# A change to a kernel

A Trainium2 kernel in raw Bass. Each change is traced through the code before it is run; then its result is given, and at the end why.

## The inputs

From the reference program:

~~~python
D_MODEL = 1024
BATCH = 1
SEQ = 1024
DEPTH = 1
D_MIX = 2 * D_MODEL
GLA_HEADS = 4
GLA_DV = D_MIX // 2
GLA_DK = GLA_DV // 2
GLA_HEAD_K = GLA_DK // GLA_HEADS
GLA_HEAD_V = GLA_DV // GLA_HEADS
GLA_GATE_RANK = 16
GLA_GATE_TAU = 16.0
GLA_CHUNK = 64
SSD_DINNER = D_MIX - GLA_DV
SSD_HEADDIM = 64
SSD_HEADS = SSD_DINNER // SSD_HEADDIM
SSD_GROUPS = 2
SSD_HPG = SSD_HEADS // SSD_GROUPS
SSD_STATE = 64
SSD_CONV = 4
SSD_CHUNK = 64
SSD_CONV_DIM = SSD_DINNER + 2 * SSD_GROUPS * SSD_STATE
IN_SIZES = (GLA_DK, GLA_DK, GLA_DV, GLA_DV, GLA_GATE_RANK, SSD_DINNER, SSD_CONV_DIM, SSD_HEADS)
D_IN_PROJ = GLA_DK * 2 + GLA_DV * 2 + GLA_GATE_RANK + SSD_DINNER + SSD_CONV_DIM + SSD_HEADS
MEM_LEN = 256
MEM_HEADS = 4
MEM_HEAD_DIM = D_MODEL // MEM_HEADS
PEER_HEADS = 8
PEER_N_KEYS = 128
PEER_EXPERTS = PEER_N_KEYS * PEER_N_KEYS
PEER_KEY_DIM = 128
PEER_HALF = PEER_KEY_DIM // 2
PEER_TOPK = 16
PEER_BLOCK = 64
DEEPNORM_ALPHA = (2.0 * DEPTH) ** 0.25
LN_EPS = 1e-5
~~~

The reference program's inputs, by name, type and shape:

~~~text
x: float32 [1, 1024, 1024]
mem: float32 [1, 256, 1024]
w_in: float32 [1, 1024, 5408]
gla_wg2: float32 [1, 16, 512]
gla_bg: float32 [1, 512]
gla_norm_g: float32 [1, 256]
ssd_conv_w: float32 [1, 4, 1280]
ssd_conv_b: float32 [1, 1280]
ssd_dt_bias: float32 [1, 16]
ssd_a_log: float32 [1, 16]
ssd_d: float32 [1, 16]
ssd_norm_g: float32 [1, 1024]
w_out: float32 [1, 2048, 1024]
ln1_g: float32 [1, 1024]
ln1_b: float32 [1, 1024]
ca_wq: float32 [1, 1024, 1024]
ca_wk: float32 [1, 1024, 1024]
ca_wv: float32 [1, 1024, 1024]
ca_wo: float32 [1, 1024, 1024]
ln2_g: float32 [1, 1024]
ln2_b: float32 [1, 1024]
peer_wq: float32 [1, 1024, 1024]
peer_keys: float32 [1, 2, 128, 64]
peer_u: float32 [1, 16384, 1024]
peer_v: float32 [1, 16384, 1024]
ln3_g: float32 [1, 1024]
ln3_b: float32 [1, 1024]
~~~

## The kernel

This version passes the check below. Parts that the changes do not touch are left out, as marked.

~~~python
from contextlib import ExitStack
import math
import concourse.bass as bass
from concourse import mybir
F32 = mybir.dt.float32
F32R = mybir.dt.float32r
U32 = mybir.dt.uint32
BF16 = mybir.dt.bfloat16
ALU = mybir.AluOpType
ACT = mybir.ActivationFunctionType
AX = mybir.AxisListType.X
P = 128
SEQ = 1024
D = 1024
TILES = SEQ // P
KC = D // P
MEM = 256
HEADS_CA = 4
MEM_SCALE = (D // HEADS_CA) ** -0.5
PHEADS = 8
NKEYS = 128
TOPK = 16
# ... lines 23 to 32 stand in the diff
ALPHA = 2.0 ** 0.25
LN_EPS = 1e-5
LEAST = -3.0e38
GLA_BLOCKS = 4
GATE_TAU = 16.0
Q_SCALE = P ** -0.5
RANK = 16
LOWS = 64
DT_ROW = 32
HEADS_SSD = 16
XBC_BLOCKS = 10
CONV = 4
KINDS = 6
LEVELS = 7
RMS_EPS = 1e-6
MIX_STEPS = 5
W_SOON = 10
BANDS = ((0, 2, 16), (2, 2, 8), (4, 4, 4), (8, 8, 2))
CELLS = sum(rows * width for _, rows, width in BANDS)
FIRST_HEADS = 3
CHUNKS = 40
GATES_CHUNK = 39
FRONT_STAGES = 58
FRONTS_AT = 20
SPAN = 45
STAGE_SLOTS = 45
CHUNK_SLOTS = 43
VALUES_AT = 1
KEEP_AT = STAGE_SLOTS + CHUNK_SLOTS + 1
STAGE_AT = {0: 0, 2: 1, 13: 10, 14: 11, 16: 13, 17: 14, 18: 15, 20: 16, 31: 25, 33: 26, 34: 27, 35: 28, 36: 29, 38: 30,
            40: 31, 51: 40, 53: 41, 54: 42, 56: 44, **{4 + q: 2 + q for q in range(8)}, **{22 + q: 17 + q for q in range(8)},
            **{42 + q: 32 + q for q in range(8)}}
GATHERED = 6
DENSE = TILES - GATHERED
DT = DENSE * P
KEPT = 6
HALF_KEYS = NKEYS // 2
TOKENS = 8
GROUPS = DT // TOKENS
GROUP_TICKS = GROUPS
HALF_TICKS = GROUP_TICKS + 2 * HALF_KEYS
SPREAD_PACE = 2
HALF_UNITS = SPREAD_PACE * GROUP_TICKS + 2 * HALF_KEYS
STREAM = 3
WEIGHED = 3
WT_STEPS = 3
NEAR_AT = 8
TAIL_STEPS = 4
def allocators(nc, ctx):
    def sb(name, shape, dt):
        return ctx.enter_context(nc.sbuf_tensor(name, shape, dt))
    def psum(name, shape, dt):
        return ctx.enter_context(nc.psum_tensor(name, shape, dt))
    def sem(name):
        return ctx.enter_context(nc.semaphore(name))
    return sb, psum, sem
ARENA = 10768
ARENA2 = 8320
ARENA3 = 4096
WIDTH = GLA_BLOCKS * P
def rounded(nc, name, shape):
    with nc.sbuf_tensor(name, shape, F32R) as twin:
        return twin
def carved(arena, widths):
    starts = [sum(widths[:i]) for i in range(len(widths))]
    return [arena[:, at:at + width] for at, width in zip(starts, widths)]
def shared_memory(nc, sb, sem):
    return dict(x_r=rounded(nc, "x_parts", [P, 2, KC, SEQ]), tables_r=rounded(nc, "tables_rounded", [P, 2 * KC * D]),
                tables=sb("memory_tables", [P, 2, KC, D], F32),
                arena_r=rounded(nc, "arena_rounded", [P, ARENA]), arena=sb("arena", [P, ARENA], F32),
                nat_r=rounded(nc, "w_nat_high", [P, 2, KC, 512]), arena2=sb("arena2", [P, ARENA2], F32),
                arena3_r=rounded(nc, "arena3_rounded", [P, ARENA3]), arena3=sb("arena3", [P, ARENA3], F32),
                far=sb("far_rows", [P, U_RING - U_NEAR + V_RING - V_NEAR, D], F32), ident=sb("ident", [P, P], F32), wv_loaded=sem("wv_loaded"), wo_loaded=sem("wo_loaded"), h1_loaded=sem("h1_loaded"))
def memory_views(shared):
    arena, arena2 = shared["arena"], shared["arena2"]
    split = "p (k n) -> p k n"
    big = arena2[:, 0:KC * D].rearrange(split, k=KC)
    return dict(mem_sb=arena[:, 0:KC * MEM].rearrange(split, k=KC), valuesT=[shared["arena3"][:, at + c * MEM:at + (c + 1) * MEM] for at, n in ((0, 6), (7 * WIDTH, 2)) for c in range(n)],
                wk=arena[:, KC * MEM:KC * MEM + KC * D].rearrange(split, k=KC), wq=big, wv=big, wqT=big,
# ... lines 112 to 118 stand in the diff
def level_views(shared):
    expo, q_lv, k_lv = (x.rearrange("p (l u) -> p l u", l=LEVELS) for x in carved(shared["arena"], (LEVELS * WIDTH,) * 3))
    qkb, ends, b_last = carved(shared["arena3"], (3 * WIDTH, 4 * WIDTH, 2 * GLA_BLOCKS))
    q_in, k_end, exp_b, exp_end = carved(ends, (WIDTH,) * 4)
    return dict(expo=expo, q_lv=q_lv, k_lv=k_lv, qkb=qkb.rearrange("p (w u) -> p w u", w=3), ends=ends, q_in=q_in, k_end=k_end,
                exp_b=exp_b, exp_end=exp_end, b_last=b_last.rearrange("p (s h) -> p s h", s=2))
def level_pairs(x, lv):
    return x.rearrange("p (n two m) -> p n two m", two=2, m=1 << lv)
def level_exponents(dve, lev):
    for lv in range(LEVELS):
        b, e = level_pairs(lev["qkb"][:, 2, :], lv), level_pairs(lev["expo"][:, lv, :], lv)
        m = 1 << lv
        ref = b[:, :, 0, m - 1:m].to_broadcast([P, WIDTH // (2 * m), m])
        dve.tensor_tensor(e[:, :, 0, :], ref, b[:, :, 0, :], ALU.subtract)
        dve.tensor_tensor(e[:, :, 1, :], b[:, :, 1, :], ref, ALU.subtract)
    b = lev["qkb"][:, 2, :].rearrange("p (h u) -> p h u", u=P)
    return dve.tensor_tensor(lev["exp_end"].rearrange("p (h u) -> p h u", u=P),
                             b[:, :, P - 1:P].to_broadcast([P, GLA_BLOCKS, P]), b, ALU.subtract)
def level_exponentials(act, lev, s):
    flat = lev["expo"].rearrange("p l u -> p (l u)")
    act.activation(flat, flat, ACT.Exp)
    act.activation(lev["exp_end"], lev["exp_end"], ACT.Exp)
    act.activation(lev["exp_b"], lev["qkb"][:, 2, :], ACT.Exp)
    return act.activation(lev["b_last"][:, s, :], lev["qkb"][:, 2, :].rearrange("p (h u) -> p h u", u=P)[:, :, P - 1], ACT.Exp)
def level_products(dve, lev):
    q, k = lev["qkb"][:, 0, :], lev["qkb"][:, 1, :]
    for lv in range(LEVELS):
        e = level_pairs(lev["expo"][:, lv, :], lv)
        dve.tensor_tensor(level_pairs(lev["q_lv"][:, lv, :], lv)[:, :, 1, :], level_pairs(q, lv)[:, :, 1, :],
                          e[:, :, 1, :], ALU.mult)
        dve.tensor_tensor(level_pairs(lev["k_lv"][:, lv, :], lv)[:, :, 0, :], level_pairs(k, lv)[:, :, 0, :],
                          e[:, :, 0, :], ALU.mult)
    dve.tensor_tensor(lev["q_in"], q, lev["exp_b"], ALU.mult)
    return dve.tensor_tensor(lev["k_end"], k, lev["exp_end"], ALU.mult)
def load_levels(sp, lev, scanT_dram, t, loaded):
    for w, b0 in enumerate((0, GLA_BLOCKS, 2 * GLA_BLOCKS + XBC_BLOCKS)):
        sp.dma_start(lev["qkb"][:, w, :].rearrange("p (b u) -> p b u", u=P),
                     scanT_dram[b0:b0 + GLA_BLOCKS, :, bass.ts(t, P)].rearrange("b p u -> p b u")).then_inc(loaded, 16)
def project_inputs(nc, a, scanT_dram, nat_dram, csT_dram, scalars, masks, shared):
    with ExitStack() as ctx:
        sb, psum, sem = allocators(nc, ctx)
        lev = level_views(shared)
        x_h, x_l = shared["x_r"][:, 0], shared["x_r"][:, 1]
        split = "p (k n) -> p k n"
        PARTS = (KC * P,) * 6
        w_tr = [x.rearrange(split, k=KC) for x in carved(shared["arena"], PARTS)[0:2]]
        rounded_parts = [x.rearrange(split, k=KC) for x in carved(shared["arena_r"], PARTS)]
        w_tr_h, w_tr_l = rounded_parts[2:4], rounded_parts[4:6]
        w_low, *tails = carved(shared["arena"], PARTS + (KC * LOWS, SEQ + CONV - 1, SEQ + CONV - 1, SEQ, SEQ))[6:]
        w_low = w_low.rearrange(split, k=KC)
        padded, conv = tails[0:2], tails[2:4]
        stage = [sb(f"stage{i}", [P, SEQ], F32) for i in range(2)]
        w_nat_flat = shared["arena3"][:, :]
        w_nat = w_nat_flat.rearrange(split, k=KC)
        w_nat_h = [shared["nat_r"][:, i] for i in range(2)]
        w_nat_l = [sb(f"w_nat_low{i}", [P, KC, 512], F32R) for i in range(2)]
        wg2 = sb("wg2", [RANK, GLA_BLOCKS * P], F32)
        small_cols = sb("small_cols", [P, GLA_BLOCKS + 5 * XBC_BLOCKS], F32)
        small_rows = sb("small_rows", [P, 2, HEADS_SSD], F32)
        tri = sb("tri1", [P, P], F32)
        ident = shared["ident"]
        ones = sb("ones1", [P, P], F32)
        early = w_nat_flat
        carry = early[:, 0:SEQ]
        low = early[0:RANK, SEQ:2 * SEQ]
        dt_rows = slice(DT_ROW, DT_ROW + HEADS_SSD)
        dt_low = early[dt_rows, SEQ:2 * SEQ]
        w_low_pair = w_nat_h[1][:, :, 0:2 * LOWS]
        w_low_h, w_low_l = w_low_pair[:, :, 0:LOWS], w_low_pair[:, :, LOWS:2 * LOWS]
        dt_tmp = sb("dt_tmp", [P, 3, TILES * HEADS_SSD], F32)
        a_neg = sb("a_neg", [P, HEADS_SSD], F32)
        a_all = sb("a_all", [P, TILES * HEADS_SSD], F32)
        group = [psum(f"group{i}", [P, 1024], F32) for i in range(4)]
        low_ps, dt_ps = group[2], group[3]
        x_raw = [early[:, i * SEQ:(i + 1) * SEQ] for i in range(4)] + [t[:, :] for t in stage + conv]
        given = sem("given1")
        x_loaded = [sem(f"x_loaded{i}") for i in range(KC)]
        w_low_loaded, w_low_split, low_made = sem("w_low_loaded"), sem("w_low_split"), sem("low_made")
        x_cut, x_split, tr_split, nat_split = sem("x_cut"), sem("x_split"), sem("tr_split"), sem("nat_split")
        tr_loaded = [sem(f"tr_loaded{i}") for i in range(2)]
# ... lines 199 to 590 left out
def mix_tokens(nc, a, scanT_dram, nat_dram, csT_dram, scalars, masks, h1_dram, shared, first_stage_done):
    with ExitStack() as ctx:
        sb, psum, sem = allocators(nc, ctx)
# ... lines 594 to 596 left out
        mem_sb, wk, wq, wv, keys_far, keys_near = (views[x] for x in ("mem_sb", "wk", "wq", "wv", "keys_far", "keys_near"))
# ... lines 598 to 674 left out
        with nc.Block() as block:
# ... lines 676 to 777 left out
            def _(pe):
# ... lines 779 to 932 left out
                def memory_scores():
                    pe.wait_ge(group_copied, QUERIES + 2)
                    per_head = KC // HEADS_CA
                    for h in range(HEADS_CA):
                        for c in range(per_head):
                            last = pe.matmul(Dk[:, h * MEM:(h + 1) * MEM], qT[:, per_head * h + c, :],
                                             key_rows(keys_near, keys_far, per_head * h + c),
# ... lines 940 to 965 left out
            def _(act):
# ... lines 967 to 969 left out
                def body(t, s):
# ... lines 971 to 999 left out
                    if first(t):
                        act.wait_ge(made["HN"], 1)
                        act.activation(hstate[:, :], place["HN"][:, 0:512], ACT.Copy).then_inc(hstate_ready, 1)
                        copy_group(flat(keys_near), B[:, :], 0)
# ... lines 1004 to 1149 left out
                    dve.sem_inc(read["O"], 1)
                    if not first(t):
                        dve.wait_ge(made["SN"], t + 1)
                        for h in range(GLA_BLOCKS):
                            e = slice(h * 256, (h + 1) * 256)
                            last = dve.scalar_tensor_tensor(state[:, e], state[:, e], b_last[:, s, h:h + 1],
                                                            place["SN"][:, e], ALU.mult, ALU.add)
                        last.then_inc(state_ready, 1)
                    dve.wait_ge(state_ready, t + 1)
                    dve.sem_inc(read["SN"], 1)
                    if not final(t):
                        level_operands(t + 1)
                    dve.wait_ge(made["YD"], t + 1)
                    dve.wait_ge(skip_ready, t + 1)
                    dve.tensor_tensor(y_sb[:, :], skip[:, :], place["YD"][:, :], ALU.add).then_inc(read["YD"], 1)
                    dve.wait_ge(read["YD"], t + 1)
                    dve.wait_ge(made["YO"], t + 1)
                    if first(t):
                        dve.sem_inc(read["YO"], 1)
                    else:
                        dve.tensor_tensor(heads(skip[:, :], 64), heads(place["YO"][:, :], 64), each(3, 64),
                                          ALU.mult).then_inc(read["YO"], 1)
                        dve.wait_ge(read["YO"], t + 1)
                        link(dve.tensor_tensor(y_sb[:, :], y_sb[:, :], skip[:, :], ALU.add))
                    dve.tensor_tensor(y_sb[:, :], y_sb[:, :], gate_in[:, 1, :], ALU.mult).then_inc(y_gated, 1)
                    if not first(t):
                        dve.wait_ge(made["HN"], t + 1)
                        link(dve.tensor_tensor(heads(hstate[:, :], 64), heads(hstate[:, :], 64),
                                               each(5, 64, hs=slice(0, 8)), ALU.mult))
                        dve.tensor_tensor(hstate[:, :], hstate[:, :], place["HN"][:, 0:512], ALU.add).then_inc(hstate_ready, 1)
                    dve.wait_ge(hstate_ready, t + 1)
                    dve.sem_inc(read["HN"], 1)
                    dve.wait_ge(y_root, t + 1)
                    link(dve.reciprocal(ms[:, 2, 4:6], ms[:, 1, 4:6]))
                    for g in range(2):
                        e = slice(g * 512, (g + 1) * 512)
                        last = dve.tensor_scalar(y_sb[:, e], y_sb[:, e], ms[:, 2, 4 + g:5 + g], None, ALU.mult)
                    last.then_inc(yg_ready, 1)
                    if not first(t):
                        norm_first(t)
                    if first(t):
                        dve.sem_inc(dve_step, MIX_STEPS - done[0])
                        done[0] = MIX_STEPS
                    assert done[0] == MIX_STEPS
                dve.wait_ge(consts, CONSTS)
                def memory_softmax():
                    dve.wait_ge(group_done, SCORED + 1)
                    dve.tensor_reduce(rowmax, Dk[:, :].rearrange("p (h m) -> p h m", m=MEM), AX, ALU.max).then_inc(dve_step, 1)
                    dve.wait_ge(dve_step, MIX_STEPS * TILES + 1)
                    dve.tensor_scalar(negmax, rowmax, -MEM_SCALE, None, ALU.mult).then_inc(dve_step, 1)
                    dve.wait_ge(act_step, 2 * TILES + 1)
                    dve.reciprocal(pinv, psums).then_inc(dve_step, 1)
                tiles(dve, body)
                norm_sums(TILES - 1)
                norm_second(TILES - 1)
                memory_softmax()
                norm_first(TILES)
                norm_sums(TILES)
                norm_second(TILES)
def retrieval_constants(nc, sb, sem):
    return dict(pwq_r=rounded(nc, "pwq_rounded", [P, KC * D]), pwq=sb("pwq", [P, KC, D], F32), keys=sb("keys", [P, NKEYS], F32),
                iota=sb("iota3", [P, NKEYS + TOPK], F32), consts_loaded=sem("consts3_loaded"), pwq_loaded=sem("pwq_loaded"))
def attend_and_retrieve(nc, a, h1_dram, h2_dram, out, shared, kept):
    with ExitStack() as ctx:
        sb, psum, sem = allocators(nc, ctx)
        peer_u, peer_uT, peer_v = a["u"], a["uT"], a["v"]
        pwq, keys, iota, consts_loaded, pwq_loaded = (
            kept[k] for k in ("pwq", "keys", "iota", "consts_loaded", "pwq_loaded"))
        ln, ln_r = (shared[x][:, :].rearrange("p (w n) -> p w n", w=4) for x in ("arena3", "arena3_r"))
        tables, ident, h1_loaded, wo_loaded = (shared[k] for k in ("tables", "ident", "h1_loaded", "wo_loaded"))
        views = memory_views(shared)
        valuesT, values, keys_far, keys_near, wqT, norm2 = (
            views[x] for x in ("valuesT", "values", "keys_far", "keys_near", "wqT", "norm2"))
        heads, wo = views["turned_q"], tables[:, 1]
        headsT = heads.rearrange("p (k t) -> p k t", t=P)
        u_near, work, h1, spread_near, vals = carved(shared["arena"], (U_NEAR * D, 4 * D, D, V_NEAR * QUAD, 2 * PHEADS * TOPK))
        u_near = u_near.rearrange("p (s n) -> p s n", s=U_NEAR)
        spread_near = spread_near.rearrange("p (s n) -> p s n", s=V_NEAR)
        vals = vals.rearrange("p (h k) -> p h k", k=TOPK)
        work_r = carved(shared["arena_r"], (U_NEAR * D, 4 * D))[1]
# ... lines 1230 to 1236 stand in the diff
        row_first = iota[:, NKEYS:NKEYS + TOPK]
        eps = sb("eps3", [P, 1], F32)
        h2 = sb("h2", [P, 2, D], F32)
        scores = work[:, 0:2 * D]
        probs = work[:, 2 * D:3 * D]
        pqT = probs.rearrange("p (h t) -> p h t", t=P)
        turned = work[:, 3 * D:4 * D]
        hT = turned.rearrange("p (k t) -> p k t", t=P)
        pre2 = h1[:, :]
        comb = sb("comb", [P, QUAD], F32)
        idx_v = sb("idx_v", [P, KEPT, PICKS], mybir.dt.int32)
        gates_v = sb("gates_v", [P, KEPT, PICKS], F32)
        idx = sb("idx", [P, KEPT, PICKS], mybir.dt.int32)
        act_u = sb("act_u", [P, 2, TOPK], F32)
        gelu_v = sb("gelu_v", [P, 2, TOPK], F32)
        w_v = sb("w_v", [P, 2, TOPK], F32)
        vidx = sb("vidx", [P, 2 * PHEADS, TOPK], U32)
        bidx = sb("bidx", [P, PHEADS, TOPK], U32)
        vidx_f = vidx[:, :, :].bitcast(F32)
        place_half = (vals[:, PHEADS:2 * PHEADS, :].rearrange("p h k -> p (h k)"), best[:, :, :].rearrange("p h k -> p (h k)"))
        gexp = bidx[:, :, :].bitcast(F32)
        gsum = sb("gsum", [P, PHEADS], F32)
        ginv = sb("ginv", [P, PHEADS], F32)
        negmax = sb("negmax", [P, HEADS_CA], F32)
        rowmax = sb("rowmax", [P, HEADS_CA], F32)
        psums = sb("prob_sums", [P, HEADS_CA], F32)
        pinv = sb("prob_inv", [P, HEADS_CA], F32)
        stats = sb("stats3", [P, 2, 2, 6], F32)
        moments = sb("moments3", [P, 2, 2], F32)
        std = sb("std3", [P, 2], F32)
        rstd = sb("rstd3", [P, 2], F32)
        acc = psum("acc", [P, D], F32)
        small = psum("small3", [P, D], F32)
        wide = psum("wide3", [P, 2 * D], F32)
        h2_near = wide[:, D:2 * D]
        picksT_near = wide[:, 0:3 * DT].rearrange("p (w t) -> p w t", w=3)
        chosen = tables[:, :, :, :].rearrange("p a k n -> p (a k n)").rearrange("p (i t) -> p i t", t=DT)
        dense_h2 = tables[:, 1, KC - DENSE:KC, :]
        stream = pwq[:, :, :].rearrange("p k n -> p (k n)")
        uT_ring = stream[:, 0:STREAM * D].rearrange("p (s k e) -> p s k e", s=STREAM, k=KC)
        vb_ring = stream[:, STREAM * D:2 * STREAM * D].rearrange("p (s n) -> p s n", s=STREAM)
        dense_hT = stream[:, 2 * STREAM * D:2 * STREAM * D + KC * DT].rearrange("p (k t) -> p k t", k=KC)
        hot2 = work[:, 0:2 * D].rearrange("p (s t i) -> p s t i", s=2, t=TOKENS)
        hot1 = work[:, 2 * D:3 * D].rearrange("p (s t i) -> p s t i", s=2, t=TOKENS)
        gelu_d = work[:, 3 * D:3 * D + WEIGHED * DT].rearrange("p (s t) -> p s t", s=WEIGHED)
        wT_h = work_r[:, 3 * D:3 * D + WEIGHED * DT].rearrange("p (s t) -> p s t", s=WEIGHED)
        wT_l = shared["tables_r"][:, :].rearrange("p (i t) -> p i t", t=DT)
        vb_h = ln_r[:, 0:2, :]
        vb_l = kept["pwq_r"][:, STREAM * D:2 * STREAM * D].rearrange("p (s n) -> p s n", s=STREAM)
        last_h2 = work[:, 0:2 * D].rearrange("p (e n) -> p e n", e=DENSE)
        final_rows = tables[:, :, :, :].rearrange("p a k n -> p (a k) n")
        final_spread = work[:, 2 * D:2 * D + FINAL * QUAD].rearrange("p (s n) -> p s n", s=FINAL)
        picksT = h1[:, 0:3 * DT].rearrange("p (w t) -> p w t", w=3)
        HALF_D = D // 2
        emptied = [x[:, 0:SIDE, :].rearrange("p k n -> p (k n)") for x in (idx_v, gates_v, idx)]
        emptied = [emptied[0].bitcast(F32), emptied[1], emptied[2].bitcast(F32), work[:, 2 * D + HALF_D:3 * D]]
        held = emptied[0:3] + [work[:, 3 * D:3 * D + HALF_D]]
        wqT_loaded, ln_loaded = sem("wqT_loaded"), sem("ln3_loaded")
        first_done, first_copied = sem("first_done"), sem("first_copied")
        GROUP_BLOCKS = D // MEM
        lower, upper = wide[:, 0:D], wide[:, D:2 * D]
        score_place = (acc, acc, acc, small, lower, acc, small, lower)
        value_place = (acc, small) * (KC // 2)
        VALUES_FREED = tuple(range(-1, KC - 1))
        HEADS, VALUES_TURNED, SCORES_A = 0, 2, 4
        QUERIES, KEY_SCORES, SCORES_B = 5, 6, 7
        SCORE_STEPS = (4, 7, 8, 9, 10, 11, 12, 13)
        VALUE_TABLE = 14
        FIRST_ALL = VALUE_TABLE + KC
        u_landed = [sem(f"u_landed{i}") for i in range(U_RING)]
        v_landed = [sem(f"v_landed{i}") for i in range(V_QUADS)]
        final_landed = [sem(f"final_landed{i}") for i in range(FINAL // SIDE)]
        dot_done = sem("dot_done")
        gelu_done = sem("gelu_done")
        w_ready = sem("w_ready")
        diag_ready = sem("diag_ready")
        v_used = sem("v_used")
        acc_copied = sem("acc_copied")
        h2_stored, h2_loaded, h2_near_ready = sem("h2_stored"), sem("h2_loaded"), sem("h2_near_ready")
        dense_loaded, dense_turned, dense_ready = sem("dense_h2_loaded"), sem("dense_turned"), sem("dense_ready")
        picks_ready, picks_turned, picksT_ready = sem("picks_ready"), sem("picks_turned"), sem("picksT_ready")
        hot_step, hot_ready = sem("hot_step"), sem("hot_ready")
        chosen_made, chosen_ready = sem("chosen_made"), sem("chosen_ready")
        uT_landed = [sem(f"uT_landed{i}") for i in range(STREAM)]
        vb_landed = [sem(f"vb_landed{i}") for i in range(STREAM)]
        uT_used, vb_used = sem("uT_used"), sem("vb_used")
        gelu_d_done, wT_ready = sem("gelu_d_done"), sem("wT_ready")
        vb_h_ready, vb_l_ready = sem("vb_h_ready"), sem("vb_l_ready")
        last_loaded = sem("last_h2_loaded")
        y3_ready = sem("y3_ready")
        y3_stored = sem("y3_stored")
        var3_ready, std3_ready = sem("var3_ready"), sem("std3_ready")
        h1T_made, h1T_ready = sem("h1T_made"), sem("h1T_ready")
        att_made = sem("att_made")
        negmax_ready = sem("negmax_ready")
        probs_exp = sem("probs_exp")
        probs_ready = sem("probs_ready")
        pinv_ready = sem("pinv_ready")
        probsT_made, probsT_ready = sem("probsT_made"), sem("probsT_ready")
        ca_made = sem("ca_made")
        var2_ready, std2_ready = sem("var2_ready"), sem("std2_ready")
        h2_ready = sem("h2_ready")
        h2T_made, h2T_ready = sem("h2T_made"), sem("h2T_ready")
        pq_made, pq_ready = sem("pq_made"), sem("pq_ready")
        keyscores_made, keyscores_ready = sem("keyscores_made"), sem("keyscores_ready")
        gate_logits, gate_exp = sem("gate_logits"), sem("gate_exp")
        idx_ready, idx_v_ready, gates_ready = sem("idx_ready"), sem("idx_v_ready"), sem("gates_ready")
        gates_made = sem("gates_made")
        comb_ready = sem("comb_ready")
        front_step, pick_step = sem("front_step"), sem("pick_step")
        tail_step = sem("tail_step")
        part_kept, part_step = sem("part_kept"), sem("part_step")
        SLOTS = GATHERED * PICKS
        PICKS_AT = FRONTS_AT + (TILES - 2) * SPAN + STAGE_SLOTS + CHUNK_SLOTS + 1
        FROM_SBUF = 3
        TURN_AT = PICKS_AT - CHUNK_SLOTS // 2
        DENSE_AT = PICKS_AT + 2
        DENSE_END = SLOTS - 16
        FIRST_TICK = (SPREAD_PACE * GROUP_TICKS + 3) * (DENSE_END - DENSE_AT) // (2 * HALF_UNITS)
        NEAR_END = DENSE_AT + FIRST_TICK - 4
        def tiles(body, last):
            for t in range(GATHERED):
                body(t, t % 2)
            last(GATHERED, 0)
        def near(t, n):
            slot = PICKS * t + n
            return slot < NEAR_END and n >= (NEAR_AT if t > 0 else 0) or BACK_AT <= slot < BACK_END
        def begins(f):
            return FRONTS_AT + (f - 1) * SPAN
        def stages_at(slot):
            return [(f, n) for f in range(1, TILES) for n, at in sorted(STAGE_AT.items()) if at == slot - begins(f)]
        def chunks_at(slot):
            return [(f, c) for f in range(1, TILES) for c in range(CHUNKS)
                    if c * CHUNK_SLOTS // CHUNKS == slot - begins(f) - STAGE_SLOTS]
        def keeps_at(slot):
            return [(f, slot - begins(f) - KEEP_AT) for f in range(1, GATHERED)
                    if 0 <= slot - begins(f) - KEEP_AT < SIDE * SIDE // 2]
        def tick_slot(tick):
            b, r = tick // HALF_TICKS, tick % HALF_TICKS
            units = b * HALF_UNITS + SPREAD_PACE * min(r, GROUP_TICKS) + max(r - GROUP_TICKS, 0)
            return DENSE_AT + units * (DENSE_END - DENSE_AT) // (2 * HALF_UNITS)
        BACK_AT = tick_slot(HALF_TICKS) + NEAR_AT
        BACK_END = tick_slot(HALF_TICKS + GROUP_TICKS + 3) - 4
        def ticks_at(slot):
            return [tick for tick in range(2 * HALF_TICKS) if tick_slot(tick) == slot]
        def block_tick(i, late):
            b, j = i // HALF_KEYS, i % HALF_KEYS
            return b * HALF_TICKS + GROUP_TICKS + (j if j < 2 else 2 * j - 2) + late
        def split_tick(i):
            b, j = i // HALF_KEYS, i % HALF_KEYS
            return b * HALF_TICKS + GROUP_TICKS + min(2 * j + 1, HALF_KEYS - 2 + j)
        def split_at(tick):
            return [i for i in range(NKEYS) if split_tick(i) == tick]
        def final_place(g):
            return g - (SLOTS - FINAL)
        def u_row(g):
            at = g % U_RING
            return u_near[:, at, :] if at < U_NEAR else far[:, at - U_NEAR, :]
        def v_row(g):
# ... lines 1396 to 1409 stand in the diff
            @block.sync
            def _(sp):
                def next_h1(f):
                    sp.wait_ge(h2_ready, f)
                    if f >= 2:
                        sp.wait_ge(h2_stored, 16 * (f - 1))
                        sp.wait_ge(h2T_made, f)
                    sp.dma_start(h1[:, :], h1_dram[f]).then_inc(h1_loaded, 16)
                def store_h2(f):
                    sp.wait_ge(h2_ready, f + 1)
                    sp.dma_start(h2_dram[f], pre2).then_inc(h2_stored, 16)
                def load_h2(t):
                    sp.wait_ge(h2_stored, 16 * t)
                    if t >= 2:
                        sp.wait_ge(y3_stored, 16 * (t - 1))
                    sp.dma_start(h2[:, t % 2, :], h2_dram[t]).then_inc(h2_loaded, 16)
                def store_y3(t, turn, source):
                    sp.wait_ge(y3_ready, turn)
                    sp.dma_start(out[t], source).then_inc(y3_stored, 16)
                def load_uT(i):
                    if i == 0:
                        sp.wait_ge(pq_made, TILES)
                    if i >= STREAM:
                        sp.wait_ge(uT_used, i - STREAM + 1)
                    sp.dma_start(uT_ring[:, i % STREAM, :, :], peer_uT[i]).then_inc(uT_landed[i % STREAM], 16)
                def load_vb(i):
                    if i >= STREAM:
                        sp.wait_ge(vb_used, i - STREAM + 1)
                    sp.dma_start(vb_ring[:, i % STREAM, :], peer_v[i * NKEYS:(i + 1) * NKEYS, :]
                                 ).then_inc(vb_landed[i % STREAM], 16)
                def load_dense_h2():
                    sp.wait_ge(h2_stored, 16 * (TILES - 1))
                    sp.wait_ge(ca_made, TILES)
                    sp.dma_start(dense_h2, h2_dram[GATHERED:TILES].rearrange("e p n -> p e n")
                                 ).then_inc(dense_loaded, 16)
                def load_last_h2():
                    sp.wait_ge(chosen_made, 2 * GROUPS)
                    sp.dma_start(last_h2, h2_dram[GATHERED:TILES].rearrange("e p n -> p e n")
                                 ).then_inc(last_loaded, 16)
                for dst, source in ((iota[:, :], a["iota"]), (norm2, a["ln"][:, 0:2, :]), (keys[:, :], a["keysT"])):
                    sp.dma_start(dst, source).then_inc(consts_loaded, 16)
                sp.dma_start(wqT, a["wqT"]).then_inc(wqT_loaded, 16)
                sp.dma_start(pwq[:, :, :], a["peer_wq"]).then_inc(pwq_loaded, 16)
                next_h1(1)
                for slot in range(SLOTS):
                    if slot == VALUES_AT + KC:
                        sp.wait_ge(first_done, FIRST_ALL)
                        sp.dma_start(ln[:, :, :], a["ln"]).then_inc(ln_loaded, 16)
                    for f, stage in stages_at(slot):
                        if stage == 38:
                            store_h2(f)
                            if f < TILES - 1:
                                next_h1(f + 1)
                            if f == 1:
                                load_h2(1)
                            if f == TILES - 1:
                                load_dense_h2()
                    t, n = slot // PICKS - 1, slot % PICKS
                    if t >= 0 and n == LAG + 8:
                        store_y3(t, t + 1, h2[:, t % 2, :])
                        if t + 2 < GATHERED:
                            load_h2(t + 2)
                    if slot == begins(TILES - 1) + STAGE_SLOTS:
                        for i in range(STREAM):
                            load_uT(i)
                            load_vb(i)
                    for i in range(STREAM, NKEYS):
                        if tick_slot(block_tick(i - STREAM, 1)) == slot:
                            load_uT(i)
                        if tick_slot(block_tick(i - STREAM, 5)) == slot:
                            load_vb(i)
                    if slot == tick_slot(HALF_TICKS + GROUP_TICKS + 8):
                        load_last_h2()
                for e in range(DENSE):
                    store_y3(GATHERED + e, GATHERED + e, last_h2[:, e, :])
                store_y3(GATHERED - 1, TILES, h2[:, (GATHERED - 1) % 2, :])
                sp.wait_ge(y3_stored, 16 * TILES)
            @block.gpsimd
            def _(pool):
                def gather_u(t, s, n):
                    g = PICKS * t + n
                    if t == 0 and n in (0, FIRST_HEADS * TOPK):
                        pool.wait_ge(idx_ready, 1 if n == 0 else 2)
                    elif n == 0:
                        pool.wait_ge(idx_ready, t + 2)
                    if g >= U_RING:
                        pool.wait_ge(dot_done, g - U_RING + 1)
                    pool.indirect_dma_start(out=u_row(g), out_offset=None, in_=peer_u,
                                            in_offset=bass.IndirectOffsetOnAxis(ap=idx[:, t % KEPT, n:n + 1], axis=0)
                                            ).then_inc(u_landed[g % U_RING], 16)
                def gather_v(t, s, n):
                    g = PICKS * t + n
                    if g == 0:
                        pool.wait_ge(first_done, VALUE_TABLE)
                    if t == 0 and n in (0, FIRST_HEADS * TOPK):
                        pool.wait_ge(idx_v_ready, 1 if n == 0 else 2)
                    elif n == 0:
                        pool.wait_ge(idx_v_ready, t + 2)
                    if final_place(g) == 0:
                        pool.wait_ge(vb_used, NKEYS)
                    elif V_RING <= g < SLOTS - FINAL:
                        pool.wait_ge(v_used, (g - V_RING) // SIDE + 1)
                    pool.indirect_dma_start(out=v_row(g), out_offset=None, in_=peer_v,
                                            in_offset=bass.IndirectOffsetOnAxis(ap=idx_v[:, t % KEPT, n:n + 1], axis=0)
                                            ).then_inc(v_signal(g), 16)
                def body(t, s):
                    for n in range(PICKS):
                        gather_u(t, s, n)
                        if n >= LAG or t > 0:
                            gather_v(*lagged(t, s, n))
                def last(t, s):
                    for n in range(LAG):
                        gather_v(*lagged(t, s, n))
                tiles(body, last)
            @block.tensor
            def _(pe):
                def combine(t, s, n):
                    g = PICKS * t + n
                    if n % SIDE < SIDE - 1:
                        return
                    pe.wait_ge(diag_ready, g + 1)
                    if n == SIDE - 1 and t > 0:
                        pe.wait_ge(acc_copied, t)
                    if final_place(g) >= 0:
                        pe.wait_ge(final_landed[final_place(g) // SIDE], 16 * SIDE)
                    else:
                        pe.wait_ge(v_landed[g // SIDE % V_QUADS], 16 * SIDE * (g // SIDE // V_QUADS + 1))
                    for half in range(2):
                        for c in range(SIDE):
                            at = g - SIDE + 1 + c
                            last = pe.matmul(acc[c * QUAD:(c + 1) * QUAD, half * 512:(half + 1) * 512],
                                             spread_row(at), v_row(at)[:, half * 512:(half + 1) * 512],
                                             start=(n == SIDE - 1), stop=(n == PICKS - 1))
                    last.then_inc(v_used, 1)
                def to_T(source):
                    for k in range(KC):
                        last = pe.transpose(small[:, k * P:(k + 1) * P], source[:, k * P:(k + 1) * P], ident[:, :])
                    return last
                def front(f, s, n):
                    if n == 0:
                        pe.wait_ge(h1_loaded, 16 * (f + 1))
                        pe.wait_ge(keyscores_ready, f)
                        if f == 1:
                            pe.wait_ge(first_copied, FIRST_ALL)
                        to_T(h1).then_inc(h1T_made, 1)
                    if 4 <= n < 12:
                        q = n - 4
                        if q == 0:
                            pe.wait_ge(h1T_ready, f)
                            pe.wait_ge(keyscores_ready, f)
                        for k in range(2 * (q % 4), 2 * (q % 4) + 2):
                            c = q // 4
                            last = pe.matmul(wide[:, c * 512:(c + 1) * 512], hT[:, k, :],
                                             mem_scores_w[:, k, c * 512:(c + 1) * 512],
                                             start=(k == 0), stop=(k == KC - 1))
                        if q == 7:
                            last.then_inc(att_made, 1)
                    if n == 18:
                        if f > 0:
                            pe.wait_ge(probs_ready, f)
                        to_T(probs).then_inc(probsT_made, 1)
                    if 22 <= n < 30 and f > 0:
                        q = n - 22
                        if q == 0:
                            pe.wait_ge(probsT_ready, f + 1)
                        for k in range(2 * (q % 4), 2 * (q % 4) + 2):
                            c = q // 4
                            last = pe.matmul(wide[:, c * 512:(c + 1) * 512],
# ... lines 1578 to 1681 left out
                def first_heads():
                    pe.wait_ge(probsT_ready, 1)
                    for c in range(KC):
# ... lines 1685 to 1688 left out
                        if c % (KC // 2) == KC // 2 - 1:
                            last.then_inc(first_done, 1)
# ... lines 1691 to 1698 left out
                def turn_values(g):
# ... lines 1700 to 1704 left out
                    last.then_inc(first_done, 1)
                def score_table(r, freed):
                    pe.wait_ge(first_copied, freed)
                    for h in range(HEADS_CA):
                        for c in range(per_head):
                            last = pe.matmul(score_place[r][:, h * MEM:(h + 1) * MEM],
                                             wqT[:, per_head * h + c, r * P:(r + 1) * P],
                                             key_rows(keys_near, keys_far, per_head * h + c),
                                             start=(c == 0), stop=(c == per_head - 1))
                    last.then_inc(first_done, 1)
                def value_table(i):
                    pe.wait_ge(first_copied, VALUE_TABLE + VALUES_FREED[i])
# ... lines 1717 to 1723 left out
                    last.then_inc(first_done, 1)
# ... lines 1725 to 1746 left out
                pick_queries(range(FIRST_HEADS)).then_inc(first_done, 1)
                pe.wait_ge(first_copied, QUERIES + 1)
                pe.wait_ge(consts_loaded, 49)
                key_scores(range(FIRST_HEADS), (wide[:, 0:512], wide[:, 512:1024])).then_inc(first_done, 1)
# ... lines 1751 to 1762 left out
                pe.wait_ge(first_copied, VALUE_TABLE)
# ... lines 1764 to 1783 left out
            def _(act):
                def gelus(t, h):
# ... lines 1786 to 1788 left out
                    for r in range(SIDE):
                        for c in range(SIDE):
                            last = act.activation(
                                gelu_v[r * QUAD:(r + 1) * QUAD, h % 2, :].rearrange("p (b c) -> p b c", c=SIDE)[:, :, c],
                                act_u[c * QUAD:(c + 1) * QUAD, h % 2, :].rearrange("p (b r) -> p b r", r=SIDE)[:, :, r],
                                ACT.Gelu)
                    last.then_inc(gelu_done, 1)
                def spread(t, s, n):
# ... lines 1797 to 1802 left out
                    if V_RING <= g < SLOTS - FINAL:
                        act.wait_ge(v_used, (g - V_RING) // SIDE + 1)
# ... lines 1805 to 1854 left out
                def keep(f, n):
# ... lines 1856 to 1860 left out
                    for to, source in ((idx_v[:, at, :], idx[:, at, :]),
                                       (gates_v[:, at, :], gexp.rearrange("p h k -> p (h k)"))):
                        for r, c in pairs:
                            last = act.activation(
                                to[r * QUAD:(r + 1) * QUAD, :].rearrange("p (b c) -> p b c", c=SIDE)[:, :, c],
                                source[c * QUAD:(c + 1) * QUAD, :].rearrange("p (b r) -> p b r", r=SIDE)[:, :, r],
# ... lines 1867 to 1927 left out
                def copy_first(to, source, g):
                    act.wait_ge(first_done, g + 1)
# ... lines 1930 to 1932 left out
                def copy_value_table(i):
                    h, n = i // 2, i % 2
                    copy_first(mem_values_w[:, 2 * h:2 * h + 2, n * 512:(n + 1) * 512],
                               value_place[i][:, :].rearrange("p (m n) -> p m n", m=2), VALUE_TABLE + i)
# ... lines 1937 to 1942 left out
                act.wait_ge(first_done, VALUES_TURNED + 2)
# ... lines 1944 to 1951 left out
                act.wait_ge(first_done, KEY_SCORES + 1)
# ... lines 1953 to 2009 left out
            def _(dve):
                def dot(t, s, n):
# ... lines 2012 to 2014 left out
                    dve.wait_ge(u_landed[g % U_RING], 16 * (g // U_RING + 1))
# ... lines 2016 to 2097 left out
                def regroup(to, source):
                    for r in range(SIDE):
                        for c in range(SIDE):
                            last = dve.tensor_copy(
                                to[r * QUAD:(r + 1) * QUAD, :].rearrange("p (b c) -> p b c", c=SIDE)[:, :, c],
                                source[c * QUAD:(c + 1) * QUAD, :].rearrange("p (b r) -> p b r", r=SIDE)[:, :, r])
# ... lines 2104 to 2297 left out
                for c in range(SIDE):
                    rows = slice(c * QUAD, (c + 1) * QUAD)
# ... lines 2300 to 2339 left out
def program(nc, a, out):
# ... lines 2341 to 2343 left out
    h1 = nc.dram_tensor("h1_dram", (TILES, P, D), F32).ap()
    h2 = nc.dram_tensor("h2_dram", (TILES, P, D), F32).ap()
    with ExitStack() as ctx:
        sb, psum, sem = allocators(nc, ctx)
        shared = shared_memory(nc, sb, sem)
# ... lines 2349 to 2420 left out
~~~

## The check

Each version is built for the chip and then run in the instruction-level simulator with its race detector on. The run must end, and the outputs must be finite and agree with the reference within bounds. A version can fail by a data race, a semaphore race, a deadlock, NaN or inf, wrong values, a read of memory that it has not written, or a refusal by the build. The simulator fills memory that was never written with NaN and refuses most reads of bytes that still belong to an earlier tile.

## Change 1, to the kernel above

~~~diff
--- before.py
+++ after.py
@@ -23,10 +23,11 @@
 PICKS = PHEADS * TOPK
 LAG = TOPK + 4
 U_NEAR = 5
-U_RING = 6
+U_RING = 8
 V_NEAR = 8
-V_RING = 10
-V_QUADS = 3
+V_RING = 8
+V_QUADS = 2
+KEYS_ROW = 2
 QUAD = 32
 SIDE = 4
 FINAL = TOPK
@@ -112,7 +113,7 @@
                 norm2=arena[:, 2 * D:4 * D].rearrange("p (w n) -> p w n", w=2),
                 turned_q=arena[:, 4 * D:5 * D], values=arena[:, 5 * D:7 * D].rearrange("p (m n) -> p m n", m=MEM // P),
                 probs=arena[:, 7 * D:8 * D], turned=arena[:, 8 * D:9 * D], h1=arena[:, 9 * D:10 * D],
-                keys_near=shared["far"][:, U_RING - U_NEAR, :].rearrange(split, k=KC // 2),
+                keys_near=shared["far"][:, KEYS_ROW, :].rearrange(split, k=KC // 2),
                 keys_far=shared["arena3"][:, 5 * WIDTH:7 * WIDTH].rearrange(split, k=KC // 2))
 def key_rows(near, far, c):
     return near[:, c, :] if c < KC // 2 else far[:, c - KC // 2, :]
@@ -1230,7 +1231,6 @@
         v_near, best = carved(shared["arena2"], (V_NEAR * D, PHEADS * TOPK))
         v_near = v_near.rearrange("p (s n) -> p s n", s=V_NEAR)
         far = shared["far"]
-        spread_far = sb("far_spread", [P, V_RING - V_NEAR, QUAD], F32)
         best = best.rearrange("p (h k) -> p h k", k=TOPK)
         mem_scores_w, mem_values_w = tables[:, 0], tables[:, 1]
         iota16 = iota[:, 0:TOPK]
@@ -1396,14 +1396,14 @@
             at = g % V_RING
             if final_place(g) >= 0:
                 return final_rows[:, final_place(g), :]
-            return v_near[:, at, :] if at < V_NEAR else far[:, U_RING - U_NEAR + at - V_NEAR, :]
+            return v_near[:, at, :]
         def v_signal(g):
             return final_landed[final_place(g) // SIDE] if final_place(g) >= 0 else v_landed[g // SIDE % V_QUADS]
         def spread_row(g):
             at = g % V_RING
             if final_place(g) >= 0:
                 return final_spread[:, final_place(g), :]
-            return spread_near[:, at, :] if at < V_NEAR else spread_far[:, at - V_NEAR, :]
+            return spread_near[:, at, :]
         def lagged(t, s, n):
             return (t, s, n - LAG) if n >= LAG else (t - 1, 1 - s, PICKS + n - LAG)
         with nc.Block() as block:
~~~

### Trace

1. The hunks in order.
 - Constants: U_RING 6 to 8, V_RING 10 to 8, V_QUADS 3 to 2, new KEYS_ROW = 2. These touch `far`, `u_landed`, `v_landed`, and every wait or index made from the ring sizes.
 - `keys_near` moves from `far` row U_RING - U_NEAR (1 before) to row 2.
 - `spread_far` is removed.
 - `v_row` and `spread_row` lose their far branch.

2. Shape and space of `far`. It has `U_RING - U_NEAR + V_RING - V_NEAR` rows: before 1 + 2 = 3, after 3 + 0 = 3. Row 2 exists, and the tensor keeps its size. Removing `far_spread` frees 2*32*4 = 256 bytes per partition. Semaphores: `u_landed` gains two and `v_landed` loses one, a net +1. The Trainium skill gives 256 per NeuronCore; the full total cannot be formed because many declarations are left out.

3. Indices of the rings. `u_row(g)`: g%8 in 0..4 gives u_near rows 0..4, and 5, 6, 7 give far rows 0, 1, 2. `v_row(g)`: g%8 in 0..7 gives v_near rows 0..7, all inside V_NEAR = 8. `spread_row` gives spread_near 0..7, also inside. No index leaves its buffer. The final 16 slots (g from 752 to 767) go to `final_rows` and `final_spread` as before.

4. Does the V ring's reuse stay ordered? `pool.wait_ge(v_used, (g - V_RING) // SIDE + 1)`. For g = 8 the wait is 1, so `combine` on slots 0..3 has finished, and slot 8 overwrites row 0. For g = 11 the wait is 1, and row 3 was read by the same quad. For g = 12 the wait is 2. For g = 751 the wait is 743//4+1 = 186, which covers the quad of slots 740..743, and slot 743 is the row's previous user. The spreading engine waits the same value for `spread_row`. This is ordered.

5. Can two quads mix on `v_landed` with only two semaphores? Quad 0 uses v_landed[0], quad 1 uses [1], quad 2 (g = 8..11) uses [0] again. `combine` for quad 0 waits 16*4*(0//2+1) = 64 on [0]. Increments of quad 2 are issued only after v_used >= 1, which follows that wait. The wait of quad 2 is 16*4*(2//2+1) = 128. No foreign increment can meet either wait. The last ordinary quad is 187 (g = 748..751): semaphore [1], value 64*(93+1) = 6016, and its gathers wait for v_used 186, after quad 185, the previous user of [1]. This closes.

6. The U ring. `gather_u` waits `dot_done, g - U_RING + 1` for g >= 8: g = 8 waits 1, g = 767 waits 760. Slot 8 reuses row 0, last read by dot 0. `u_landed[g % 8]` is waited at 16*(g//8+1), with one gather in flight per semaphore. This closes for reuse inside the ring. It leaves g = 0..7 with no `dot_done` wait at all, where before only g = 0..5 had none.

7. Could the shorter V ring deadlock? Pool stuck at `gather_v(m)` has already issued `gather_u` up to m+20. The needed combine covers slots up to at most m-5. Their spreads need the head's 16 dots, so at most slot m+10, and those u rows are issued. Pool itself closes no cycle. The PE and ACT slot bodies that interleave `combine`, `spread` and `front` are left out in part, so a cycle there cannot be tested from print.

8. Who owns far row 2 now? `keys_near` is `far[:, KEYS_ROW, :]`, and slot 7 of the U ring is `far[:, 7 - 5, :]`, the same row 2. Before, keys_near sat in row 1, which was `v_row` slot 8 (6 - 5 + 8 - 8 = 1). The owner changed from the V ring to the U ring, so the guards change too.

9. Writer of keys_near: in `mix_tokens`, `copy_group(flat(keys_near), B[:, :], 0)` on the first tile. Readers: `memory_scores` there, and in the second phase `score_table(r, freed)`, whose matmuls take `key_rows(keys_near, keys_far, per_head * h + c)`, keys_near for chunks 0..3. Its steps are `SCORE_STEPS = (4, 7, 8, 9, 10, 11, 12, 13)`: eight tables, one at step 4 and seven at steps 7..13, each ending in `last.then_inc(first_done, 1)`. The last read of keys_near is therefore complete when first_done reaches 14 = VALUE_TABLE.

10. Old guard on the row: `gather_v` has `if g == 0: pool.wait_ge(first_done, VALUE_TABLE)`. Every V gather, slot 8 included, follows that wait on the Pool queue, so all eight score tables were done before row 1 was overwritten.

11. New writer of the row: `gather_u(0, 0, 7)`. In `body`, t = 0 runs gather_u for n = 0, 1, ..., and gather_v only from n >= LAG = 20. So the `first_done >= 14` wait stands behind gather_u 20, while gather_u 7 is issued before it. For n = 7, `t == 0 and n in (0, 48)` is false, n is not 0, and 7 >= 8 is false. The only wait that precedes the write is gather_u 0's `pool.wait_ge(idx_ready, 1)`.

12. Does `idx_ready >= 1` imply that the score tables are finished? The first index set covers FIRST_HEADS = 3 heads. Its inputs are `pick_queries(range(FIRST_HEADS))` (step 5) and `key_scores(range(FIRST_HEADS), ...)` (KEY_SCORES = 6). Seven tables carry steps 7..13, after it on the PE queue. The indices of the first three heads need no score table as data. The DVE lines that raise idx_ready are left out, so an incidental wait there cannot be excluded by print. The layout points the other way: `best` starts at V_NEAR*D = 8192 in arena2, exactly past wqT's KC*D = 8192 columns, so picking can run beside tables that still read wqT. The separate wait for first_done 14 before V gathers, which overwrite wqT through v_near, would also be idle if the indices already implied it.

13. Would the other early U rows suffer? Slot 5 writes far row 0 as before. Slot 6 writes row 1, formerly keys_near and now without a printed user in this span. Only slot 7 meets live data.

14. The overlap. Once idx_ready is 1, Pool issues eight gathers at once, and the eighth writes all 1024 columns of far row 2. PE may still be in `score_table` for any of steps 7..13, reading those bytes as the moving operand. No printed semaphore joins the two. By the Trainium skill on DMA the ordering available is a semaphore wait on the issuing side, and that wait is missing. On a schedule where the gather lands early, expert rows would replace keys and the scores would also be wrong, but the race detector meets the unordered pair first.

15. Weighing. Ring arithmetic, landing semaphores and space close. The fault is the write of `u_row(7)` against the reads of `keys_near` in steps 7..13, unordered unless an unseen DVE wait covers it. A hang from the shorter V ring is only a remote possibility. The forecast is a data race.

Verdict before the run: it fails with a data race (chance of passing: 8 in 100).

### Result

The version failed with a data race.

~~~text
RaceCondition: Single-core race (core 0)
WRITE(far_rows) without proper synchronization with prior op READ(far_rows) which is PE instruction #3430, but this WRITE is only synchronized with PE instructions through #3355. The current op is SDMA packets on SWDGE queue 0 (qPoolDynamic) engines 0,1,2,3,4,5,6,7,8,9,10,11,12,13,14,15 (#7 on engine 0).
Prior Instruction I-12145 :  PE Matmult wait:S[first_copied]>=7 out=[dt.float32@wide3_set:[[2048, 128], [1, 256]]] in=[dt.float32@far_rows_set+2048:[[3072, 128], [1, 256]], dt.float32@arena2_set+512:[[8320, 128], [1, 128]]] start_tensor_calc=True stop_tensor_calc=False tile_size=(128, 128) tile_position=(0, 0) 
Current Instruction I-5844 :  PL DMACopy out=[dt.float32@far_rows_set+2048:[[3072, 128], [1, 1024]]] in=[dt.float32@in_u_dram_set:[[1024, 16384], [1, 1024]], dt.int32@idx_set+7:[[768, 128], [1, 1]], R[Pool_last_index_5842]] queue=qPoolDynamic mode=Copy oob_is_err=True cce_op=AluOpType.bypass single_packet=False ant_dge_precooked=False  update:S[u_landed7]+=16
~~~

## Trying a fix

Step 11 found it: the write is `gather_u` of slot 7 (`idx_set+7`, `u_landed7`) into `far_rows_set+2048`; PE #3430 is `score_table` with r = 4 reading `keys_near`, beyond #3355. That gather needs the wait for `VALUE_TABLE` counts of `first_done`; rows 0 and 1 hold no keys.

~~~diff
--- before.py
+++ after.py
@@ -1493,4 +1493,6 @@
                     elif n == 0:
                         pool.wait_ge(idx_ready, t + 2)
+                    if g == U_NEAR + KEYS_ROW:
+                        pool.wait_ge(first_done, VALUE_TABLE)
                     if g >= U_RING:
                         pool.wait_ge(dot_done, g - U_RING + 1)
~~~

Slot 5 + 2 = 7 now waits for `first_done` 14, raised after the eighth score table, so every read of `keys_near` precedes the write. Later gathers into the row follow on the Pool queue. Rings, tensors and semaphores keep their sizes. The risk is a deadlock if a table waits for a dot past slot 6, in left-out lines; the tables likely precede the slots. A fault of the eight-row V ring may also have been hidden. Chance of passing: 85 in 100.

The patched version passed the check.

The pass confirms that the wait orders gather 7 after the eight score tables and that no deadlock or second fault shows in the simulator; the patched version was not run on a chip. It cures the fault. Given up: U gather 7, and on the Pool queue the U gathers behind it up to 20, can no longer overlap the seven score tables of steps 7..13; both rings keep eight rows. That the tables precede the slots was a guess at left-out lines.

## Why change 1 failed

The rule is that a DMA which overwrites bytes still being read by another engine's compute must be held by a wait on its issuing engine that covers the last read. The Trainium skill's page on DMA states its basis: the DMA engines do not wait on semaphores, so any wait happens on the issuing sequencer before dispatch. The message reports that no such wait covered the read. Before the change the keys row belonged to V slot 8, and the wait in `gather_v` at `g == 0` stood ahead of every V gather. A chip has no other ordering here; an early gather would replace keys that later tables read.

The trace in hindsight. Steps 8 to 12 decided it: the new owner of far row 2, the reads up to step 13, and gather 7 issued before the wait for 14. Step 12 rested partly on left-out DVE lines that raise `idx_ready`; the message settles that doubt, since the ordering it reports stops short of the read. Its further argument from the placement of `best` was inference. Step 7 left a cycle among left-out PE and ACT lines open; the patched version keeps the same rings and lag and ran to the end, so that doubt is closed for the simulator.

To carry over. When ring sizes change and a buffer shared with another phase moves to a different ring's slot, find the new writer's first use of that slot and check that a wait which covers the last read of the shared buffer, directly or through other waits, comes before it on the issuing queue.
